# A change to a kernel

A Trainium2 kernel in raw Bass. Each change is traced through the code before it is run; then its result is given, and at the end why.

## The inputs

From the reference program:

~~~python
D_MODEL = 1024
BATCH = 1
SEQ = 128
DEPTH = 2
DEC_BATCH = 1
DEC_SEQ = 512
PAST_LEN = 256
GRID_W = 64
HEAD_DIM = 64
W_A = D_MODEL // 4
W_B = D_MODEL // 2
W_C = D_MODEL - W_A - W_B
H_A = W_A // HEAD_DIM
HD_A = HEAD_DIM
RWKV_DECAY_LORA = 64
RWKV_ICLR_LORA = 64
RWKV_GATE_LORA = 128
DECAY_SCALE = 0.606531
H_B = W_B // HEAD_DIM
DV = HEAD_DIM
DK = HEAD_DIM // 2
ROPE_PAIRS = DK // 4
ROPE_BASE = 10000.0
Q_BLOCK = 128
LRU_BW = HEAD_DIM
LRU_BLOCKS = W_C // LRU_BW
CONV_W = 4
CONV_LEFT = 2
LRU_C = 8.0
PEER_HEADS = 8
PEER_N_KEYS = 128
PEER_TOPK = 16
PEER_DQ = 256
N_EXPERTS = PEER_N_KEYS ** 2
PEER_BLOCK = 128
D_IN = 3 * W_A + 3 * W_B + 2 * W_C
SPLIT_POINTS = (W_A, 2 * W_A, 3 * W_A, 3 * W_A + W_B, 3 * W_A + 2 * W_B, 3 * W_A + 3 * W_B, 3 * W_A + 3 * W_B + W_C)
RMS_EPS = 1e-6
GN_EPS = 64e-5
kernel_name = 'hybrid_diffusion_rwkv7_diffattn_rglru_peer_step'
~~~

The reference program's inputs, by name, type and shape:

~~~text
x_prompt: float32 [1, 128, 1024]
x_sample: float32 [1, 512, 1024]
c: float32 [1, 1024]
cache_k: float32 [1, 2, 8, 256, 64]
cache_v: float32 [1, 2, 8, 256, 64]
state_rwkv: float32 [1, 2, 2, 4, 64, 64]
state_lru: float32 [1, 2, 2, 256]
c_ctx: float32 [1024]
mod_w: float32 [2, 1024, 6144]
mod_b: float32 [2, 6144]
norm1_g: float32 [2, 1024]
norm2_g: float32 [2, 1024]
w_in: float32 [2, 1024, 2816]
w_out: float32 [2, 1024, 1024]
rwkv_w0: float32 [2, 2, 256]
rwkv_wA: float32 [2, 2, 1024, 64]
rwkv_wB: float32 [2, 2, 64, 256]
rwkv_a0: float32 [2, 2, 256]
rwkv_aA: float32 [2, 2, 1024, 64]
rwkv_aB: float32 [2, 2, 64, 256]
rwkv_gA: float32 [2, 1024, 128]
rwkv_gB: float32 [2, 128, 256]
rwkv_kk: float32 [2, 256]
rwkv_ka: float32 [2, 256]
rwkv_rk: float32 [2, 4, 64]
rwkv_ln_g: float32 [2, 256]
diff_lq1: float32 [2, 32]
diff_lk1: float32 [2, 32]
diff_lq2: float32 [2, 32]
diff_lk2: float32 [2, 32]
diff_subln_g: float32 [2, 64]
lru_conv_w: float32 [2, 4, 256]
lru_conv_b: float32 [2, 256]
lru_wa: float32 [2, 2, 4, 64, 64]
lru_ba: float32 [2, 2, 256]
lru_wx: float32 [2, 2, 4, 64, 64]
lru_bx: float32 [2, 2, 256]
lru_lambda: float32 [2, 2, 256]
peer_wq: float32 [2, 1024, 2048]
peer_keys: float32 [2, 8, 2, 128, 128]
peer_u: float32 [2, 16384, 1024]
peer_v: float32 [2, 16384, 1024]
final_norm_g: float32 [1024]
~~~

## The kernel

This version passes the check below. Parts that the changes do not touch are left out, as marked.

~~~python
from contextlib import ExitStack
import numpy as np
import concourse.bass as bass
from concourse import mybir
F32 = mybir.dt.float32
U32 = mybir.dt.uint32
F32R = mybir.dt.float32r
BF16 = mybir.dt.bfloat16
ALU = mybir.AluOpType
ACT = mybir.ActivationFunctionType
AX = mybir.AxisListType
P = 128
D = 1024
DEPTH = 2
NS = 512
NPR = 128
NT = NS + NPR
TILES = NT // P
PAST = 256
GRID_W = 64
KC = D // P
HD = 64
# ... lines 23 to 26 left out
DK = 32
CC = 2
DECAY_SCALE = 0.606531
CH = 64
PH = 8
TOPK = 16
NKEY = 128
# ... lines 34 to 42 left out
CI = {}
# ... lines 44 to 48 left out
NKEEP = 4 * P
VI = {}
# ... lines 51 to 57 stand in the diff
class Counter:
    def __init__(self, eng, sem):
        self.eng, self.sem, self.n = eng, sem, 0
    def did(self, inst):
        inst.then_inc(self.sem, 1)
        self.n += 1
    def wait(self):
        self.eng.wait_ge(self.sem, self.n)
    def then(self, inst):
        self.did(inst)
        self.wait()
class Program:
    def __init__(self, nc, ctx, dram):
        self.nc, self.ctx, self.dram = nc, ctx, dram
        self.sems = []
        self.n = 0
    def sem(self, name):
        s = self.phase.enter_context(self.nc.semaphore(name))
# ... lines 76 to 88 stand in the diff
                        b += 1
                    pool.sem_clear(range(a, b))
        self.phase.close()
    def sb(self, st, name, shape, dt=F32):
        self.n += 1
        return st.enter_context(self.nc.sbuf_tensor(f"{name}_{self.n}", shape, dt))
def load_stage(g, l):
    nc, d = g.nc, g.dram
    loaded, done, ex = g.sem("vectors_loaded"), g.sem("lambda_steps"), g.sem("lambda_exps")
    sp, lam_exp = g.sem("softplus_steps"), g.sem("lru_lambda_exp")
    vec = g.vec
    def v(name, a=0, b=None):
        at, w = VI[name]
        return vec[:, at + a:at + (w if b is None else b)]
    g.v = v
    with nc.Block() as block:
        @block.sync
        def _(sync):
            sync.dma_start(vec[:, :], d["vecs"][l]).then_inc(loaded, 16)
        @block.vector
        def _(ve):
            c = Counter(ve, done)
            ve.wait_ge(loaded, 16)
            lq = v("lq").rearrange("p (a k) -> p a k", a=4)
# ... lines 113 to 117 left out
            c.then(ve.tensor_tensor(g.lam[:, 0:1], g.lam[:, 0:1], v("laminit"), ALU.add))
            c.then(ve.tensor_scalar(g.lam[:, 1:2], g.lam[:, 0:1], -1.0, None, ALU.mult))
            c.then(ve.tensor_scalar(g.lam[:, 2:3], v("laminit"), -1.0, 1.0, ALU.mult, ALU.add))
# ... lines 121 to 125 left out
        def _(act):
            c = Counter(act, sp)
            act.wait_ge(loaded, 16)
            act.wait_ge(done, 4)
            nc.scalar.activation(g.tiny[:, 2:4], g.tiny[:, 0:2], ACT.Exp).then_inc(ex, 1)
            nc.scalar.activation(g.nsp2[:, :], v("lam"), ACT.Exp, scale=-1.0).then_inc(lam_exp, 1)
            act.wait_ge(lam_exp, 1)
            c.did(nc.scalar.activation(g.nsp[:, :], g.nsp2[:, :], ACT.Ln, bias=1.0))
def split3(pe, out, lhs, rhs, start=True, stop=True):
    pe.matmul(out, lhs[1], rhs[0], start=start, stop=False)
    pe.matmul(out, lhs[0], rhs[1], start=False, stop=False)
    return pe.matmul(out, lhs[0], rhs[0], start=False, stop=stop)
def halves(ap):
    return ap.rearrange("p (h n) -> p h n", n=H2)
def gemm(g, name, weights, n_out, R, SR, rhs, take, source, prefetch=None):
# ... lines 141 to 144 left out
        before = source(st)
        raw = g.sb(st, f"{name}_raw", [P, R, KC, P])
        hi = g.sb(st, f"{name}_hi", [P, SR, KC, P], F32R)
        lo = g.sb(st, f"{name}_lo", [P, SR, KC, P], F32R)
        @block.sync
        def _(sync):
            sync.sem_inc(w_lo, R)
            if prefetch is not None:
                prefetch(sync)
            with sync.Fori(0, n_out // R) as i:
                for j in range(R):
                    sync.wait_ge(w_lo, i * R + (j + 1))
                    sync.dma_start(raw[:, j, :, :], weights(i * R + j)).then_inc(w_in[j], 16)
# ... lines 158 to 181 left out
            def column(i, j):
                pe.wait_ge(w_lo, i * R + (j + 1 + R))
                pe.wait_ge(taken, i * R + (j + 1))
                for h in range(2):
                    for kc in range(KC):
                        mm = chunk(j, h, kc)
                mm.then_inc(ready, 1)
# ... lines 189 to 204 left out
            def low(i, j):
                i, j = i + j // R, j % R
                ve.wait_ge(w_hi, i * R + (j + 1))
                s = j % SR
                ve.tensor_tensor(lo[:, s, :, :], raw[:, j, :, :], hi[:, s, :, :].bitcast(F32), ALU.subtract).then_inc(w_lo, 1)
            def turn(i, last):
                for j in range(R):
                    ve.wait_ge(ready, i * R + (j + 1 + SR))
                    take(ve, i * R + j, g.ps[:, 2 * j:2 * j + 2, 0:H2]).then_inc(taken, 1)
                    if not (last and j + SR >= R):
                        low(i, j + SR)
# ... lines 216 to 228 left out
    def __init__(self, g, st, weights, out, n):
        self.g, self.weights, self.out, self.n = g, weights, out, n
        self.ring = g.sb(st, "mod_ring", [P, 2, KC, MP])
        self.rows = g.sb(st, "mod_rows", [P, 2, MP])
        self.w_in = [g.sem(f"mod_w_loaded{i}") for i in range(2)]
        self.summed, self.row, self.turned, self.taken = (g.sem(f"mod_{x}") for x in ("summed", "row_taken", "transposed", "columns_taken"))
# ... lines 235 to 243 left out
        for kc in range(KC):
# ... lines 245 to 248 left out
    def turn(self, pe, i):
        pe.wait_ge(self.row, i + 1)
        if i >= 1:
            pe.wait_ge(self.taken, i)
        for c in range(MP // P):
            mm = pe.matmul(self.g.ps[:, 7, 2 * c:2 * c + 2], self.rows[:, i % 2, c * P:(c + 1) * P], self.g.groups[:, :],
                           start=True, stop=True)
        mm.then_inc(self.turned, 1)
# ... lines 257 to 277 left out
    loaded, silu, padded, grouped = (g.sem(f"cond_{x}") for x in ("loaded", "silu", "padded", "groups_ready"))
# ... lines 279 to 281 left out
        def _(sync):
            sync.dma_start(g.keep[:, :], d["consts"][:, 0:NKEEP]).then_inc(loaded, 16)
            sync.dma_start(g.cond[:, :, :], d["cond"]).then_inc(loaded, 16)
            mod.load(sync, range(DEPTH * NEARLY))
            sync.dma_start(g.xT[:, :, :], d["x"]).then_inc(loaded, 16)
            sync.wait_ge(loaded, 48)
        @block.vector
        def _(ve):
            ve.memset(g.scond[:, :, :], 0.0).then_inc(padded, 1)
            ve.wait_ge(loaded, 32)
            ve.tensor_reduce(g.groups[:, :], g.ident.rearrange("p (j m) -> p m j", m=MG)[:, 0:2, :], AX.X, ALU.add).then_inc(grouped, 1)
        @block.scalar
        def _(act):
            act.wait_ge(loaded, 32)
            act.wait_ge(padded, 1)
            nc.scalar.activation(g.scond[:, :, 0:2], g.cond[:, :, :], ACT.Silu).then_inc(silu, 1)
            for i in range(DEPTH * NEARLY + 1):
                mod.on_scalar(act, i)
        @block.tensor
        def _(pe):
            pe.wait_ge(silu, 1)
            pe.wait_ge(grouped, 1)
            for i in range(DEPTH * NEARLY + 1):
                mod.on_tensor(pe, i)
def mod_shifts(g, c, products, first, n, norm):
    v, ve = g.v, c.eng
# ... lines 308 to 313 left out
    steps = g.sem("mod_steps")
    with g.nc.Block() as block:
        @block.vector
        def _(ve):
            mod_shifts(g, Counter(ve, steps), g.modE[:, bass.ds(l * 2 * KC, 2 * KC), :], 0, 2 * KC, (0, "n1", 1))
def norm_programs(g, st, name, out, gain, shift, low=None):
    nc = g.nc
    sq_ready, sum_ready, r_ready, steps = (g.sem(f"{name}_{x}") for x in ("squared", "summed", "root", "steps"))
# ... lines 322 to 327 left out
        for kc in range(KC):
# ... lines 329 to 336 left out
        for kc in range(KC):
# ... lines 338 to 346 left out
        for kc in range(KC):
# ... lines 348 to 359 left out
        for kc in range(KC):
# ... lines 361 to 371 left out
    high, low = g.sem(f"{name}_high"), g.sem(f"{name}_low")
    def highs(act, chunks):
        for kc in chunks:
            nc.scalar.activation(hi[:, kc, :], src[:, kc, :], ACT.Copy).then_inc(high, 1)
    def lows(ve, chunks):
        for kc in chunks:
            ve.wait_ge(high, kc + 1)
            ve.tensor_tensor(lo[:, kc, :], src[:, kc, :], hi[:, kc, :].bitcast(F32), ALU.subtract).then_inc(low, 1)
    first, rest = range(KC // 2), range(KC // 2, KC)
# ... lines 381 to 393 left out
        hi = g.sb(st, "wvh", [P, 2, KC, VP], F32R)
        lo = g.sb(st, "wvl", [P, 2, KC, VP], F32R)
        @block.sync
        def _(sync):
            for c in range(NP):
                if c:
                    sync.wait_ge(w_lo, c)
                sync.dma_start(raw[:, :, :], d["w_v"][l, :, :, c * VP:(c + 1) * VP]).then_inc(w_in, 16)
        @block.scalar
        def _(act):
            for c in range(NP):
                act.wait_ge(w_in, 16 * (c + 1))
                if c >= 2:
                    act.wait_ge(ready, TILES * (c - 1))
                nc.scalar.activation(hi[:, c % 2, :, :], raw[:, :, :], ACT.Copy).then_inc(w_hi, 1)
# ... lines 409 to 422 left out
            def low(c):
                ve.wait_ge(w_hi, c + 1)
                ve.tensor_tensor(lo[:, c % 2, :, :], raw[:, :, :], hi[:, c % 2, :, :].bitcast(F32), ALU.subtract).then_inc(w_lo, 1)
# ... lines 426 to 436 left out
    loaded, out_done = g.sem("rope_consts_loaded"), g.sem("cache_stored")
# ... lines 438 to 443 left out
        at = CI["cos"][0]
# ... lines 445 to 456 left out
        def _(pe):
            pe.wait_ge(loaded, 64)
            for c in range(8):
                if c >= 2:
                    pe.wait_ge(sind, c - 1)
                pe.matmul(g.ps[:, c % 2, :], perm[:, :], g.proj[:, Q0 + c, 0:NS], start=True, stop=True).then_inc(rot, 1)
        @block.gpsimd
        def _(pool):
            pool.wait_ge(loaded, 64)
            for c in range(8):
                if c >= 2:
                    pool.wait_ge(added, c - 1)
                pool.tensor_tensor(tmp[:, 0, c % 2, :], g.proj[:, Q0 + c, 0:NS], cs[:, 0, :], ALU.mult).then_inc(cosd, 1)
# ... lines 470 to 480 left out
def head_sums(g, pe, src, ready, done, n_chunks=CA, first_bank=0):
# ... lines 482 to 488 left out
    sq, sums, steps, logs, roots = (g.sem(f"subln_{x}") for x in ("squared", "summed", "steps", "logs", "roots"))
# ... lines 490 to 502 left out
        def _(pe):
            head_sums(g, pe, lambda c: s[:, c, :], sq, sums, n_chunks=CB)
# ... lines 505 to 517 left out
    steps, agates, scans, out_st, gel = (g.sem(f"lru_{x}") for x in ("steps", "a_steps", "scans", "stored", "gelu"))
# ... lines 519 to 531 left out
        last = g.sb(st, "last", [P, 2, CC])
        @block.gpsimd
        def _(pool):
            pool.memset(w[:, :, :, :, :], 0.0).then_inc(zero, 1)
# ... lines 536 to 642 left out
    loaded, first, zs, z_tk = (g.sem(f"rwkv_{x}") for x in ("lora_loaded", "lora_in", "lora_summed", "lora_taken"))
# ... lines 644 to 655 left out
        def _(sync):
            sync.dma_start(wb[:, :, :], d["rwkv_B"][l]).then_inc(loaded, 16)
            sync.dma_start(gb[:, :], d["rwkv_gB"][l]).then_inc(loaded, 16)
            sync.dma_start(sc[:, :, :], d["consts"][:, CI["scanF"][0]:CI["scanF"][0] + 2 * NT]).then_inc(loaded, 16)
# ... lines 660 to 770 left out
def mix_stage(g, l, keep):
# ... lines 772 to 774 left out
    loaded, zeroed, stored, own, final = (g.sem(f"scan_{x}") for x in ("loaded", "zeroed", "stored", "steps", "final_states"))
    local, tok_ready, tok_taken = (g.sem(x) for x in ("local_outputs", "token_products", "token_products_taken"))
    s_ready, m_ready, e_done, r_ready, scaled = (
        g.sem(x) for x in ("scores_ready", "row_max_ready", "exps_ready", "weights_ready", "second_scaled"))
    comb, t_ready = g.sem("probs_combined"), g.sem("probs_transposed")
    pt_ready, o_ready, o_taken = g.sem("probsT_ready"), g.sem("attn_out_ready"), g.sem("attn_out_taken")
    A, B, C, W, S = 0, 1, 2, 3, 4
    OUT = CA * P
    with ExitStack() as st, nc.Block() as block:
        mask = g.sb(st, "mask", [P, 2, 2 * CH])
        low = g.sb(st, "low", [P, 3, CH])
# ... lines 786 to 800 left out
        sm = g.sb(st, "sm", [P, 2, 4])
# ... lines 802 to 1017 left out
        def _(ve):
            o = Counter(ve, own)
            def take(step, dr, name, products):
# ... lines 1021 to 1044 left out
                else:
# ... lines 1046 to 1052 left out
                    else:
# ... lines 1054 to 1056 left out
                        for c in range(CA):
                            last = ve.scalar_tensor_tensor(sz[:, dr, c, :], szt[:, c, :], pc[:, dr, c, ch:ch + 1],
# ... lines 1059 to 1061 left out
                        if i == 1:
                            out = g.outT[:, 0:CA, t * P:(t + 1) * P]
                            ve.wait_ge(local, products)
                            for bank in (A, B):
                                o.wait()
                                last = ve.tensor_tensor(out, out, g.ps[:, bank, OUT:OUT + CA * P].rearrange("p (c n) -> p c n", c=CA),
# ... lines 1068 to 1113 left out
def rwkv_finish(g, keep):
    nc, v = g.nc, g.v
    ar, gt, pc = keep
    sb_, ss, steps, sq, roots = (g.sem(f"rwkv_out_{x}") for x in ("bonus_in", "summed", "steps", "squared", "roots"))
    taken, logs = g.sem("rwkv_out_taken"), g.sem("rwkv_out_logs")
    with ExitStack() as st, nc.Block() as block:
# ... lines 1120 to 1146 left out
        def _(ve):
            k = Counter(ve, steps)
            flat = lambda n: g.flat[:, 1024 * (n % 4):1024 * (n % 4) + NT]
# ... lines 1150 to 1166 left out
def residual_take(g, part):
    def take(ve, oc, sums):
        for a, b in ((0, H2), (H2, NS), (NS, NT)):
            c, h = int(a >= NS), a // H2
            x = g.xT[:, bass.ds(oc, 1), a:b]
            i = ve.scalar_tensor_tensor(x, sums[:, h:h + 1, a - h * H2:b - h * H2], g.modT[:, bass.ds(part * KC + oc, 1), c], x,
                                        ALU.mult, ALU.add)
# ... lines 1174 to 1187 stand in the diff
    def load(self, sync, n, slot, first=False):
        if not first:
            sync.wait_ge(self.u_lo, n - 1)
        sync.dma_start(self.u[:, slot, :, :], self.g.dram["peer_u"][self.l, n]).then_inc(self.u_in[slot], 16)
    def u_high(self, act, n, slot, times, first=False):
        act.wait_ge(self.u_in[slot], times * 16)
        if not first:
            act.wait_ge(self.h_ready, n - 1)
        self.g.nc.scalar.activation(self.u2[0][:, slot, :, :], self.u[:, slot, :, :], ACT.Copy).then_inc(self.u_hi, 1)
    def u_low(self, ve, n, slot):
# ... lines 1198 to 1217 stand in the diff
        self.gelu(act, n, slot).then_inc(self.h_taken, 1)
# ... lines 1219 to 1225 stand in the diff
    lists = g.sem("sel_lists_done")
    NC = 2 * PH
    TAIL = P - TOPK // 2
    with ExitStack() as st, nc.Block() as block:
# ... lines 1230 to 1238 left out
        hi = g.sb(st, "hi", [P, 2, PH, TOPK], U32)
# ... lines 1240 to 1243 left out
        res = g.sb(st, "res", [P, 3, PH, TOPK])
        sm = g.sb(st, "sm", [P, 2, PH])
# ... lines 1246 to 1248 left out
        def _(sync):
            for n in range(IN_SELECT):
                hid.load(sync, n + 2, n % 2)
                hid.spill(sync, n, n % 2)
        @block.tensor
        def _(pe):
            def scores(t):
                if t >= 1:
                    pe.wait_ge(sc_taken, t)
# ... lines 1258 to 1264 stand in the diff
                pe.wait_ge(out_ready, t + 1)
                if t + 1 < TILES:
# ... lines 1267 to 1281 left out
        def _(act):
            def scores(t):
                act.wait_ge(sc_ready, t + 1)
                if t >= 1:
                    act.wait_ge(lists, t)
# ... lines 1287 to 1293 stand in the diff
            for t in range(TILES):
                for p, n in blocks(t):
# ... lines 1296 to 1306 left out
        def _(ve):
            k = Counter(ve, steps)
            def low(t, p):
                for q, n in blocks(t):
                    if q == p:
                        hid.u_low(ve, n + 2, n % 2)
# ... lines 1313 to 1335 left out
            for t in range(TILES):
# ... lines 1337 to 1382 left out
                for c in range(2):
                    k.did(ve.tensor_reduce(res[:, c, :, :], oh[:, c, :, :, :].rearrange("p m k h -> p h k m"), AX.X, ALU.add))
# ... lines 1385 to 1410 stand in the diff
        stage = g.sb(st, "stage", [P, 2, NKEY, GT_N])
        NO = GT_N // OCT
        def turns(eng, body):
            with eng.Fori(0, TG // 2 - 1) as i:
                for q in range(2):
                    body(i * 2 + q, q, i, False)
            for q in range(2):
                body(TG - 2 + q, q, TG // 2 - 1, True)
        @block.vector
# ... lines 1420 to 1431 stand in the diff
                keys = iota[:, :, :].unsqueeze(1).broadcast_to(dims)
# ... lines 1433 to 1435 left out
                for o in range(NO):
# ... lines 1437 to 1442 left out
                    for part in range(PARTS):
                        done = ve.tensor_tensor(oa[:, o % 2, part, :, :, :], ea[:, o % 2, :, :, :], col(2 + part, o), ALU.mult)
# ... lines 1445 to 1447 left out
        def _(pe):
            def tile(t, q, i, last):
                n, slot = t + (N0 + 1), 1 - q
                for o in range(NO):
# ... lines 1452 to 1454 left out
                    for m in range(OCT):
                        at = (4 + m // 4, (m % 4) * P)
# ... lines 1457 to 1461 left out
                    if not (last and q == 1):
# ... lines 1463 to 1469 stand in the diff
            turns(pe, tile)
        @block.scalar
        def _(act):
            act.sem_inc(taken, 1)
            act.sem_inc(store[0], 16)
# ... lines 1475 to 1485 left out
        def _(sync):
            def tile(t, q, i, last):
# ... lines 1488 to 1490 left out
                sync.wait_ge(taken, t * NO + (NO + 1))
                sync.dma_start(d["gates"][:, :, bass.ds(t, 1), :],
                               stage[:, q, :, :].rearrange("p (g b) n -> p g (b n)", b=GB).unsqueeze(2)).then_inc(store[q], 16)
# ... lines 1494 to 1523 stand in the diff
                sync.dma_start(v[:, b, :], d["peer_v"][l, :, bass.ds((i * GB + (2 * c + b)) * D, D)]).then_inc(v_in[b], 16)
            def load_gates(i):
                sync.dma_start(gw[:, :, :, :].rearrange("p t b n -> p (t b n)"),
                               d["gates"][:, bass.ds(i, 1), :, :].rearrange("p g t m -> p (g t m)")).then_inc(g_in, 16)
            def load_spilled(i, b):
                sync.dma_start(ha[:, b, :], d["hidden"][:, bass.ds(i * 2 + b, 1), :].rearrange("p o n -> p (o n)")).then_inc(s_in[b], 16)
            def turn(i, spilled, more):
# ... lines 1531 to 1553 left out
            with sync.Fori(0, LAST - 1) as i:
                turn(i, True, True)
            turn(LAST - 1, True, False)
# ... lines 1557 to 1562 stand in the diff
            def output(i, c):
                pe.wait_ge(v_lo, i * GB + (2 * c + 2))
                pe.wait_ge(w_lo, i * GB + (2 * c + 2 + 2))
                for n in range(YN):
                    t, half = divmod(n, 2)
                    m = c * YN + n
                    pe.wait_ge(y_taken, i * (2 * YN) + (m + 1))
                    for b in range(2):
                        j = 2 * c + b
# ... lines 1572 to 1582 stand in the diff
                act.wait_ge(v_in[b], i * 32 + 16 * (c + 1))
                nc.scalar.activation(v2[0][:, 2 * c + b, :], v[:, b, :], ACT.Copy).then_inc(v_hi, 1)
            def w_high(i, c, b):
                act.wait_ge(weighed, i * GB + (2 * c + b + 1))
                h = ha if c == 0 else hh
                nc.scalar.activation(w2[0][:, 2 * c + b, :], h[:, b, :], ACT.Copy).then_inc(w_hi, 1)
            def turn(i, last):
# ... lines 1590 to 1596 left out
                if not last:
                    for b in range(2):
                        hid.u_high(act, i * 2 + (AHEAD + 2 + b), b, i + (AHEAD // 2 + 2))
                    act.wait_ge(y_ready, i * (2 * YN) + 2 * YN)
                    for b in range(2):
                        v_high(i + 1, 0, b)
# ... lines 1603 to 1614 stand in the diff
                ve.wait_ge(v_hi, i * GB + (2 * c + b + 1))
# ... lines 1616 to 1624 left out
            def w_low(i, c, b):
                ve.wait_ge(w_hi, i * GB + (2 * c + b + 1))
                h = ha if c == 0 else hh
                ve.tensor_tensor(w2[1][:, 2 * c + b, :], h[:, b, :], w2[0][:, 2 * c + b, :].bitcast(F32), ALU.subtract).then_inc(w_lo, 1)
            def take(i, c, *groups):
                for n in groups:
                    t, half = divmod(n, 2)
                    m = c * YN + n
# ... lines 1633 to 1644 stand in the diff
                if not last:
                    hid.u_low(ve, i * 2 + (AHEAD + 2), 0)
# ... lines 1647 to 1660 stand in the diff
                if not last:
                    weigh(i + 1, 0, 1)
                take(i, 1, 6)
                if not last:
                    w_low(i + 1, 0, 0)
# ... lines 1666 to 1672 stand in the diff
            ve.sem_inc(w_lo, 2)
            for b in range(2):
                weigh(0, 0, b)
            for b in range(2):
# ... lines 1677 to 1695 stand in the diff
            for t in range(TILES):
                ve.wait_ge(tr, t + 1)
                c = int(t == TILES - 1)
                for kc in range(KC):
                    at = 1024 * (t % 4) + kc * P
# ... lines 1701 to 1703 left out
def build(nc, dram):
    ctx = ExitStack()
    with ctx:
        g = Program(nc, ctx, dram)
        g.ps = ctx.enter_context(nc.psum_tensor("ps", [P, 8, 512], F32))
        g.flat = g.ps[:, :, :].rearrange("p b n -> p (b n)")
        g.xT = g.sb(ctx, "xT", [P, KC, NT])
        g.keep = g.sb(ctx, "keep", [P, NKEEP])
        g.ident, g.ones, g.bones, g.iota = (g.keep[:, i * P:(i + 1) * P] for i in range(4))
# ... lines 1713 to 1729 left out
        with nc.Fori(0, DEPTH) as l:
# ... lines 1731 to 1737 left out
                    g.h2 = [g.sb(s2, f"h{x}", [P, KC, NT], F32R) for x in ("hi", "lo")]
# ... lines 1739 to 1753 left out
                    out2 = [g.sb(s2, f"out{x}", [P, KC, NT], F32R) for x in ("hi", "lo")]
                    gemm(g, "wout", lambda oc: dram["w_out"][l, oc], KC, 4, 2, out2, residual_take(g, 2),
                         lambda st: split_programs(g, "out", g.outT, *out2))
            g.end()
            g.begin()
# ... lines 1759 to 1764 stand in the diff
                        kt = g.sb(s3, "kt", [P, 2 * PH, P])
                        keys_loaded = g.sem("sel_keys_loaded")
                        qT = g.sb(s3, "qT", [P, 2 * PH, NT])
                        def prefetch(sync):
                            sync.dma_start(kt[:, :, :], dram["peer_keys"][l]).then_inc(keys_loaded, 16)
                            hid.load(sync, 0, 0, first=True)
                            hid.load(sync, 1, 1, first=True)
                        gemm(g, "query", lambda oc: dram["peer_wq"][l, oc], 2 * PH, 4, 2, g.h2,
# ... lines 1773 to 1783 stand in the diff
        with ExitStack() as s1:
            out = g.sb(s1, "out", [P, KC, NT])
            with ExitStack() as s2, nc.Block() as block:
                final = norm_programs(g, s2, "final", out, lambda kc, c: g.v("final", kc, kc + 1), None)
                @block.scalar
                def _(act):
                    final["scalar_first"](act)
                    final["scalar"](act)
# ... lines 1792 to 1795 left out
                def _(sync):
                    sync.dma_start(dram["y"], out[:, :, :]).then_inc(y_out, 16)
                    sync.wait_ge(y_out, 16)
def constants():
# ... lines 1800 to 1806 left out
    tok = np.arange(NS)
# ... lines 1808 to 1821 left out
    return np.concatenate([np.asarray(parts[k], np.float32) for k in CI], axis=1)
def kernel(**inputs):
# ... lines 1824 to 1826 left out
    L = DEPTH
    def chunks(x):
# ... lines 1829 to 1837 left out
    cols = {
# ... lines 1839 to 1843 left out
        "ba": vec(w["lru_ba"].reshape(L, -1)), "bx": vec(w["lru_bx"].reshape(L, -1)), "lam": vec(w["lru_lambda"].reshape(L, -1)),
        "lq": np.broadcast_to(np.concatenate([w[f"diff_{n}"] for n in ("lq1", "lk1", "lq2", "lk2")], 1)[:, None, :], (L, P, 4 * DK)),
# ... lines 1846 to 1851 stand in the diff
    blocks = [GB * q + b for half in ((0, 1), (2, 3)) for q in range(NG) for b in half]
    mod_w = w["mod_w"].reshape(L, KC, P, NM, MP)
    arrays = {
# ... lines 1855 to 1868 left out
        "lru_w": lru.transpose(0, 1, 4, 5, 2, 3, 6),
        "peer_wq": chunks(w["peer_wq"]),
# ... lines 1871 to 1876 stand in the diff
    dram = {k: nc.dram_tensor(k, a.shape, F32, kind="ExternalInput").ap() for k, a in arrays.items()}
    outs = {
        "y": (P, KC, NT), "new_k": (L, P, CB, NPR), "new_v": (L, P, 512),
        "new_rwkv": (L, 2, HD, 2, CA, HD), "new_lru": (L, P, 2, CC),
# ... lines 1881 to 1888 stand in the diff
    return (
# ... lines 1890 to 1895 left out
~~~

## The check

Each version is built for the chip and then run in the instruction-level simulator with its race detector on. The run must end, and the outputs must be finite and agree with the reference within bounds. A version can fail by a data race, a semaphore race, a deadlock, NaN or inf, wrong values, a read of memory that it has not written, or a refusal by the build. The simulator fills memory that was never written with NaN and refuses most reads of bytes that still belong to an earlier tile.

## Change 1, to the kernel above

~~~diff
--- before.py
+++ after.py
@@ -51,7 +51,7 @@
 _at = 0
 for _n, _w in (("mod_b", 48), ("n1", 8), ("n2", 8), ("w0", 4), ("a0", 4), ("kk", 2), ("ka", 2), ("rk", 2),
                ("lng", 2), ("sub", 1), ("convw", 8), ("convb", 2), ("ba", 4), ("bx", 4), ("lam", 4),
-               ("lq", 4 * DK), ("laminit", 1), ("final", 8), ("h0", 4)):
+               ("lq", 4 * DK), ("laminit", 1), ("final", 8), ("h0", 4), ("rows", 1)):
     VI[_n] = (_at, _w)
     _at += _w
 NVEC = _at
@@ -76,13 +76,15 @@
         self.sems.append(s)
         return s
     def begin(self):
-        self.phase, self.sems = ExitStack(), []
+        self.phase, self.sems, self.gathers = ExitStack(), [], []
     def end(self):
         nums = sorted(s.num for s in self.sems)
         runs = [n for n in nums if n - 1 not in nums]
         with self.nc.Block() as block:
             @block.gpsimd
             def _(pool):
+                for x in self.gathers:
+                    pool.dma_reset(range(x.num, x.num + 1))
                 for a in runs:
                     b = a
                     while b in nums:
@@ -1174,14 +1176,16 @@
         return i
     return take
 AHEAD = 64
-PER_TILE = 9
-IN_SELECT = 44
+PER_TILE = 10
+IN_SELECT = 48
+ND = NS
+ORDER = [TILES - 1, *range(TILES - 1)]
 class HiddenAhead:
     def __init__(self, g, st, l):
         self.g, self.l = g, l
         self.u = g.sb(st, "u", [P, 2, KC, P])
         self.u2 = [g.sb(st, f"u{x}", [P, 2, KC, P], F32R) for x in ("hi", "lo")]
-        self.hh = g.sb(st, "hh", [P, 2, NT])
+        self.hh = g.sb(st, "hh", [P, 2, ND])
         self.u_in = [g.sem(f"u_loaded{i}") for i in range(2)]
         self.spilled = [g.sem(f"hidden_stored{i}") for i in range(2)]
         self.u_hi, self.u_lo, self.h_ready, self.h_taken = (g.sem(f"exp_{x}") for x in ("u_high", "u_low", "h_ready", "h_taken"))
@@ -1198,20 +1202,19 @@
         ve.wait_ge(self.u_hi, n + 1)
         ve.tensor_tensor(self.u2[1][:, slot, :, :], self.u[:, slot, :, :], self.u2[0][:, slot, :, :].bitcast(F32),
                          ALU.subtract).then_inc(self.u_lo, 1)
-    def products(self, pe, slot, h):
-        for kc in range(KC):
-            mm = split3(pe, self.g.ps[:, 2 * slot + h, 0:H2], [x[:, slot, kc, :] for x in self.u2],
-                        [x[:, kc, h * H2:(h + 1) * H2] for x in self.g.h2], start=(kc == 0), stop=(kc == KC - 1))
+    def products(self, pe, slot, chunks):
+        for kc in chunks:
+            mm = split3(pe, self.g.ps[:, slot, :], [x[:, slot, kc, :] for x in self.u2],
+                        [x[:, kc, 0:ND] for x in self.g.h2], start=(kc == 0), stop=(kc == KC - 1))
         return mm
     def hidden(self, pe, n, slot, first=False):
         pe.wait_ge(self.u_lo, n + 1)
         if not first:
             pe.wait_ge(self.h_taken, n - 1)
-        self.products(pe, slot, 0)
-        self.products(pe, slot, 1).then_inc(self.h_ready, 1)
+        self.products(pe, slot, range(KC)).then_inc(self.h_ready, 1)
     def gelu(self, act, n, slot):
         act.wait_ge(self.h_ready, n + 1)
-        return self.g.nc.scalar.activation(halves(self.hh[:, slot, :]), self.g.ps[:, 2 * slot:2 * slot + 2, 0:H2], ACT.Gelu)
+        return self.g.nc.scalar.activation(self.hh[:, slot, :], self.g.ps[:, slot, :], ACT.Gelu)
     def gelu_to_spill(self, act, n, slot, times, first=False):
         if not first:
             act.wait_ge(self.spilled[slot], times * 16)
@@ -1219,7 +1222,16 @@
     def spill(self, sync, n, slot):
         sync.wait_ge(self.h_taken, n + 1)
         sync.dma_start(self.g.dram["hidden"][:, bass.ds(n, 1), :], self.hh[:, slot, :].unsqueeze(1)).then_inc(self.spilled[slot], 16)
-def select_stage(g, l, qT, sel, kt, loaded, hid):
+class Gathered:
+    def __init__(self, g, st):
+        self.rows_u = g.sb(st, "rows_u", [P, P], U32)
+        self.rows_v = g.sb(st, "rows_v", [P, P], U32)
+        self.share = g.sb(st, "share", [P, P])
+        self.act = g.sb(st, "act", [P, P])
+    def row_numbers(self, ve, k, rows, first, second, base):
+        k.then(ve.scalar_tensor_tensor(self.act[:, :], first, float(NKEY), second, ALU.mult, ALU.add))
+        k.did(ve.tensor_scalar(rows[:, :], self.act[:, :], base, None, ALU.add))
+def select_stage(g, l, qT, sel, kt, loaded, hid, own):
     nc, d = g.nc, g.dram
     sc_ready, sc_taken, steps = (g.sem(f"sel_{x}") for x in ("scores_ready", "scores_taken", "steps"))
     dif, ex, out_ready, tr, tr_tk = (g.sem(f"sel_{x}") for x in ("differences", "exps", "selected", "transposed", "transposes_taken"))
@@ -1258,7 +1270,7 @@
                 if t >= 2:
                     pe.wait_ge(tr_tk, t - 1)
                 for i in range(NC):
-                    mm = pe.matmul(g.ps[:, 4 + i // 4, (i % 4) * P:(i % 4 + 1) * P], qT[:, i, t * P:(t + 1) * P], kt[:, i, :],
+                    mm = pe.matmul(g.ps[:, 4 + i // 4, (i % 4) * P:(i % 4 + 1) * P], qT[:, i, ORDER[t] * P:(ORDER[t] + 1) * P], kt[:, i, :],
                                    start=True, stop=True)
                 mm.then_inc(sc_ready, 1)
             def turned(t):
@@ -1287,7 +1299,7 @@
                 nc.scalar.activation(s[:, :, :], g.flat[:, NC * P:2 * NC * P], ACT.Copy).then_inc(sc_taken, 1)
             def selected(t):
                 act.wait_ge(tr, t + 1)
-                nc.scalar.activation(sel[:, :, t * P:(t + 1) * P], g.ps[:, 4, 0:3 * P], ACT.Copy).then_inc(tr_tk, 1)
+                nc.scalar.activation(sel[:, :, ORDER[t] * P:(ORDER[t] + 1) * P], g.ps[:, 4, 0:3 * P], ACT.Copy).then_inc(tr_tk, 1)
             hid.u_high(act, 0, 0, 1, first=True)
             hid.u_high(act, 1, 1, 1, first=True)
             scores(0)
@@ -1385,26 +1397,31 @@
                     if c == 0:
                         low(t, 7)
                 k.then(ve.reciprocal(sm[:, 1, :], sm[:, 0, :]))
-                ve.tensor_tensor(res[:, 2, :, :], res[:, 2, :, :], sm[:, 1, :].unsqueeze(2).broadcast_to([P, PH, TOPK]),
-                                 ALU.mult).then_inc(out_ready, 1)
+                each = sm[:, 1, :].unsqueeze(2).broadcast_to([P, PH, TOPK])
+                if ORDER[t] == TILES - 1:
+                    flat = [res[:, c, :, :].rearrange("p h k -> p (h k)") for c in range(2)]
+                    own.row_numbers(ve, k, own.rows_u, *flat, g.v("rows"))
+                    k.then(ve.tensor_tensor(own.share[:, :].rearrange("p (h k) -> p h k", h=PH), res[:, 2, :, :], each, ALU.mult))
+                ve.tensor_tensor(res[:, 2, :, :], res[:, 2, :, :], each, ALU.mult).then_inc(out_ready, 1)
                 low(t, 8)
+                low(t, 9)
 GT_N = 32
-TG = NT // GT_N
+TG = ND // GT_N
 GB = 4
 NG = NKEY // GB
 H2 = NT // 2
 OCT = 16
 DUO = 2
 PARTS = 3
-def gates_stage(g, l, sel, hid, store):
+def gates_stage(g, l, sel, hid, store, own):
     nc, d = g.nc, g.dram
     b_ready, a_ready, mm_ready, taken = (g.sem(f"gate_{x}") for x in ("b_onehots", "a_onehots", "products", "taken"))
     a_eq, steps = g.sem("gate_a_equal"), g.sem("gate_steps")
     N0 = IN_SELECT
     with ExitStack() as st, nc.Block() as block:
         iota = g.sb(st, "iota_tokens", [P, NKEY, DUO], BF16)
-        s16 = g.sb(st, "sel16", [P, 2 + PARTS, NT], BF16)
-        rest = g.sb(st, "rest", [P, 2, NT])
+        s16 = g.sb(st, "sel16", [P, 2 + PARTS, ND], BF16)
+        rest = g.sb(st, "rest", [P, 2, ND])
         ea = g.sb(st, "ea", [P, 2, OCT // DUO, NKEY, DUO], BF16)
         oa = g.sb(st, "oa", [P, 2, PARTS, OCT // DUO, NKEY, DUO], BF16)
         ob = g.sb(st, "ob", [P, 2, OCT // DUO, NKEY, DUO], BF16)
@@ -1420,12 +1437,13 @@
         def _(ve):
             k = Counter(ve, steps)
             k.did(ve.tensor_copy(iota[:, :, :], g.iota.unsqueeze(2).broadcast_to([P, NKEY, DUO])))
-            k.did(ve.tensor_copy(s16[:, 0:3, :], sel[:, :, :]))
+            k.did(ve.tensor_copy(s16[:, 0:3, :], sel[:, :, 0:ND]))
             k.wait()
             for i in range(1, PARTS):
-                last = sel[:, 2, :] if i == 1 else rest[:, 0, :]
+                last = sel[:, 2, 0:ND] if i == 1 else rest[:, 0, :]
                 k.then(ve.tensor_tensor(rest[:, i - 1, :], last, s16[:, 1 + i, :], ALU.subtract))
                 k.then(ve.tensor_copy(s16[:, 2 + i, :], rest[:, i - 1, :]))
+            own.row_numbers(ve, k, own.rows_v, sel[:, 0, ND:NT], sel[:, 1, ND:NT], g.v("rows"))
             ve.sem_inc(mm_ready, 2)
             def tile(t, q, i, last):
                 dims = [P, OCT // DUO, NKEY, DUO]
@@ -1463,7 +1481,7 @@
                         if o == 0:
                             pe.wait_ge(hid.u_lo, n + 1)
                             pe.wait_ge(hid.h_taken, n - 1)
-                        half = hid.products(pe, slot, o)
+                        half = hid.products(pe, slot, range(o * KC // NO, (o + 1) * KC // NO))
                         if o == NO - 1:
                             half.then_inc(hid.h_ready, 1)
             hid.hidden(pe, N0, 0)
@@ -1494,30 +1512,65 @@
             hid.load(sync, N0 + 2, 0)
             hid.load(sync, N0 + 3, 1)
             turns(sync, tile)
-def experts_stage(g, l, acc, hid, gates_stored):
+RING = 6
+HEAD = 8
+PER_TURN = 6
+FIRST_V = (P - HEAD) // PER_TURN + 1
+STEPS = 32
+GROUPS = P // STEPS
+STEPS_PER_TURN = 3
+WIN = 2 * STEPS - 1
+def experts_stage(g, l, acc, hid, gates_stored, own):
     nc, d = g.nc, g.dram
-    YN = 2 * TILES
+    YN = 2 * (ND // P)
     v_in = [g.sem(f"v_loaded{i}") for i in range(2)]
     s_in = [g.sem(f"spill_loaded{i}") for i in range(2)]
     g_in = g.sem("gates_loaded")
     v_hi, v_lo, weighed, w_hi, w_lo, y_ready, y_taken = (
         g.sem(f"exp_{x}") for x in ("v_high", "v_low", "weighed", "w_high", "w_low", "y_ready", "y_taken"))
+    row_in = [g.sem(f"row_gathered{i}") for i in range(RING)]
+    g.gathers += row_in
+    turned_h, tok_ready, dots, acted, shared, turned_w, w_ready, zeros, cols, steps = (
+        g.sem(f"own_{x}") for x in ("h_turned", "h_ready", "dots", "acts_ready", "acts_weighed", "acts_turned", "acts_moved",
+                                    "windows_zeroed", "columns_set", "values_added"))
     hh = hid.hh
     with ExitStack() as st, nc.Block() as block:
         v = g.sb(st, "v", [P, 2, D])
         gw = g.sb(st, "gw", [P, TG, GB, GT_N])
-        ha = g.sb(st, "ha", [P, 2, NT])
+        ha = g.sb(st, "ha", [P, 2, ND])
         v2 = [g.sb(st, f"v{x}", [P, GB, D], F32R) for x in ("hi", "lo")]
-        w2 = [g.sb(st, f"w{x}", [P, GB, NT], F32R) for x in ("hi", "lo")]
+        w2 = [g.sb(st, f"w{x}", [P, GB, ND], F32R) for x in ("hi", "lo")]
+        tok = g.sb(st, "htok", [P, D])
+        ring = g.sb(st, "ring", [P, RING, D])
+        wt = own.act
+        windows = tok[:, 0:STEPS_PER_TURN * GROUPS * WIN]
+        win = windows.rearrange("p (r j n) -> p r j n", r=STEPS_PER_TURN, j=GROUPS)
         LAST = NG - 1
         def stores_done(eng):
             for q in range(2):
                 eng.wait_ge(gates_stored[q], 16 * (TG // 2 + 1))
                 eng.wait_ge(hid.spilled[q], 16 * (AHEAD // 2))
-        def turns(eng, turn):
-            with eng.Fori(0, LAST) as i:
-                turn(i, False)
-            turn(LAST, True)
+        def token(n):
+            return n % GROUPS * STEPS + n // GROUPS
+        def steps_of(i):
+            return range((i - FIRST_V) * STEPS_PER_TURN, min((i - FIRST_V + 1) * STEPS_PER_TURN, STEPS))
+        @block.gpsimd
+        def _(pool):
+            stores_done(pool)
+            u_rows = d["peer_u_rows"]
+            v_rows = d["peer_v"].rearrange("l i (j d) -> (l i j) d", d=D)
+            for m in range(2 * P):
+                if m < P:
+                    if m >= RING:
+                        pool.wait_ge(dots, m - RING + 1)
+                    table, rows = u_rows, own.rows_u[:, m:m + 1]
+                else:
+                    if m - RING < P:
+                        pool.wait_ge(dots, m - RING + 1)
+                    else:
+                        pool.wait_ge(steps, (m - RING - P) // GROUPS + 1)
+                    table, rows = v_rows, own.rows_v[:, token(m - P):token(m - P) + 1]
+                pool.indirect_dma_start(ring[:, m % RING, :], None, table, bass.IndirectOffsetOnAxis(rows, 0)).then_inc(row_in[m % RING], 16)
         @block.sync
         def _(sync):
             def load_v(i, c, b):
@@ -1557,6 +1610,12 @@
             turn(LAST, False, False)
         @block.tensor
         def _(pe):
+            def tokens_first():
+                for kc in range(KC):
+                    for j, x in enumerate(g.h2):
+                        mm = pe.matmul(g.flat[:, 1024 + kc * P:1024 + (kc + 1) * P], x[:, kc, ND:NT].bitcast(F32), g.ident,
+                                       start=(j == 0), stop=(j == 1))
+                mm.then_inc(turned_h, 1)
             def hidden(i):
                 for b in range(2):
                     hid.hidden(pe, i * 2 + (AHEAD + b), b)
@@ -1572,11 +1631,34 @@
                         mm = split3(pe, g.ps[:, 4 + m % 4, :], [x[:, j, t * P:(t + 1) * P] for x in w2],
                                     [x[:, j, half * 512:(half + 1) * 512] for x in v2], start=(b == 0), stop=(b == 1))
                     mm.then_inc(y_ready, 1)
-            def turn(i, last):
+            def values(s):
+                pe.wait_ge(cols, s + 1)
+                for j in range(GROUPS):
+                    m = P + s * GROUPS + j
+                    pe.wait_ge(row_in[m % RING], 16 * (m // RING + 1))
+                for half in range(2):
+                    for j in range(GROUPS):
+                        m = P + s * GROUPS + j
+                        mm = pe.matmul(g.ps[j * STEPS:(j + 1) * STEPS, 2 + half, :],
+                                       win[:, s % STEPS_PER_TURN, j, STEPS - 1 - s:WIN - s],
+                                       ring[:, m % RING, half * 512:(half + 1) * 512],
+                                       start=(s == 0), stop=(s == STEPS - 1), skip_group_check=True)
+                mm.then_inc(steps, 1)
+            def turn(i):
                 hidden(i)
                 output(i, 0)
                 output(i, 1)
-            turns(pe, turn)
+            tokens_first()
+            with pe.Fori(0, FIRST_V) as i:
+                turn(i)
+            pe.wait_ge(shared, 1)
+            pe.transpose(g.ps[:, 2, 0:P], own.act[:, :], g.ident).then_inc(turned_w, 1)
+            for i in range(FIRST_V, NG):
+                mine = list(steps_of(i))
+                for k, stage in enumerate((lambda: hidden(i), lambda: output(i, 0), lambda: output(i, 1))):
+                    stage()
+                    for s in mine[k:k + 1]:
+                        values(s)
         @block.scalar
         def _(act):
             def v_high(i, c, b):
@@ -1603,12 +1685,23 @@
                     for b in range(2):
                         w_high(i + 1, 0, b)
             act.sem_inc(y_ready, YN)
+            act.wait_ge(turned_h, 1)
+            nc.scalar.activation(tok[:, :], g.flat[:, 1024:2048], ACT.Copy).then_inc(tok_ready, 1)
             stores_done(act)
             for b in range(2):
                 v_high(0, 0, b)
             for b in range(2):
                 w_high(0, 0, b)
-            turns(act, turn)
+            with act.Fori(0, FIRST_V - 1) as i:
+                turn(i, False)
+            act.wait_ge(dots, P)
+            nc.scalar.activation(own.act[:, :], own.act[:, :], ACT.Gelu).then_inc(acted, 1)
+            turn(FIRST_V - 1, False)
+            act.wait_ge(turned_w, 1)
+            nc.scalar.activation(wt[:, :], g.ps[:, 2, 0:P], ACT.Copy).then_inc(w_ready, 1)
+            with act.Fori(FIRST_V, LAST) as i:
+                turn(i, False)
+            turn(LAST, True)
         @block.vector
         def _(ve):
             def v_low(i, c, b):
@@ -1633,12 +1726,33 @@
                     ve.wait_ge(y_ready, i * (2 * YN) + (m + 1 + YN))
                     a = acc[:, t, half * 512:(half + 1) * 512]
                     ve.tensor_tensor(a, a, g.ps[:, 4 + m % 4, :], ALU.add).then_inc(y_taken, 1)
-            def turn(i, last):
+            def dot(column, slot, times):
+                ve.wait_ge(row_in[slot], times * 16)
+                x = ring[:, slot, :]
+                ve.scalar_tensor_tensor(x, x, 1.0, tok[:, :], ALU.mult, ALU.mult,
+                                        accum_out=own.act[:, column]).then_inc(dots, 1)
+            def column(s):
+                if s >= STEPS_PER_TURN:
+                    ve.wait_ge(steps, s - STEPS_PER_TURN + 1)
+                ve.tensor_copy(win[:, s % STEPS_PER_TURN, :, STEPS - 1],
+                               wt[:, :].rearrange("p (j s) -> p j s", s=STEPS)[:, :, s]).then_inc(cols, 1)
+            def turn(i, last, dotted, mine):
+                def dotting(*which):
+                    for q in which if dotted else ():
+                        m = HEAD + q
+                        dot(bass.ds(i * PER_TURN + m, 1), m % RING, i + (m // RING + 1))
                 v_low(i, 1, 0)
                 v_low(i, 1, 1)
+                for s in mine[:2]:
+                    column(s)
+                dotting(0, 1)
                 weigh(i, 1, 0)
+                dotting(2)
                 w_low(i, 1, 0)
+                dotting(3)
                 weigh(i, 1, 1)
+                for s in mine[2:]:
+                    column(s)
                 take(i, 0, 0)
                 w_low(i, 1, 1)
                 take(i, 0, 1, 2)
@@ -1647,14 +1761,17 @@
                 take(i, 0, 3, 4)
                 if not last:
                     hid.u_low(ve, i * 2 + (AHEAD + 3), 1)
-                take(i, 0, 5, 6, 7, 8, 9)
+                take(i, 0, 5, 6)
+                dotting(4)
+                take(i, 0, 7)
                 take(i, 1, 0, 1)
                 if not last:
                     v_low(i + 1, 0, 0)
-                take(i, 1, 2, 3)
+                take(i, 1, 2)
                 if not last:
                     v_low(i + 1, 0, 1)
-                take(i, 1, 4)
+                take(i, 1, 3, 4)
+                dotting(5)
                 if not last:
                     weigh(i + 1, 0, 0)
                 take(i, 1, 5)
@@ -1666,7 +1783,6 @@
                 take(i, 1, 7)
                 if not last:
                     w_low(i + 1, 0, 1)
-                take(i, 1, 8, 9)
             stores_done(ve)
             ve.memset(acc[:, :, :], 0.0).then_inc(y_taken, 4)
             ve.wait_ge(y_taken, 4)
@@ -1677,19 +1793,39 @@
                 v_low(0, 0, b)
             for b in range(2):
                 w_low(0, 0, b)
-            turns(ve, turn)
+            ve.wait_ge(tok_ready, 1)
+            for m in range(HEAD):
+                dot(slice(m, m + 1), m % RING, m // RING + 1)
+            with ve.Fori(0, FIRST_V - 1) as i:
+                turn(i, False, True, ())
+            ve.wait_ge(acted, 1)
+            ve.tensor_tensor(own.act[:, :], own.act[:, :], own.share[:, :], ALU.mult).then_inc(shared, 1)
+            ve.wait_ge(dots, P)
+            ve.memset(windows, 0.0).then_inc(zeros, 1)
+            turn(FIRST_V - 1, False, False, ())
+            ve.wait_ge(zeros, 1)
+            ve.wait_ge(w_ready, 1)
+            for i in range(FIRST_V, NG):
+                turn(i, i == LAST, False, list(steps_of(i)))
 def fold_stage(g, acc):
     nc = g.nc
-    tr, tk = g.sem("fold_transposed"), g.sem("fold_taken")
-    with nc.Block() as block:
+    tr, tk, moved = g.sem("fold_transposed"), g.sem("fold_taken"), g.sem("fold_gathered_moved")
+    with ExitStack() as st, nc.Block() as block:
+        last = g.sb(st, "last", [P, D])
+        @block.scalar
+        def _(act):
+            nc.scalar.activation(last[:, :], g.flat[:, 2 * 512:2 * 512 + D], ACT.Copy).then_inc(moved, 1)
         @block.tensor
         def _(pe):
             for t in range(TILES):
                 if t >= 4:
                     pe.wait_ge(tk, t - 3)
+                if t == 1:
+                    pe.wait_ge(moved, 1)
                 for kc in range(KC):
                     at = 1024 * (t % 4) + kc * P
-                    mm = pe.transpose(g.flat[:, at:at + P], acc[:, t, kc * P:(kc + 1) * P], g.ident)
+                    src = acc[:, t, kc * P:(kc + 1) * P] if t < TILES - 1 else last[:, kc * P:(kc + 1) * P]
+                    mm = pe.transpose(g.flat[:, at:at + P], src, g.ident)
                 mm.then_inc(tr, 1)
         @block.vector
         def _(ve):
@@ -1759,6 +1895,7 @@
             with ExitStack() as s1:
                 g.h2 = [g.sb(s1, f"h{x}", [P, KC, NT], F32R) for x in ("hi", "lo")]
                 hid = HiddenAhead(g, s1, l)
+                own = Gathered(g, s1)
                 with ExitStack() as s2:
                     sel = g.sb(s2, "sel", [P, 3, NT])
                     with ExitStack() as s3:
@@ -1773,11 +1910,11 @@
                              lambda ve, oc, sums: ve.tensor_copy(qT[:, bass.ds(oc, 1), :].rearrange("p o (h n) -> p (o h) n", n=H2), sums),
                              lambda st: norm_programs(g, st, "norm2", g.h2[0], lambda kc, c: g.gain[:, 1, kc, c:c + 1],
                                                       lambda kc, c: g.modT[:, 3 * KC + kc, c:c + 1], low=g.h2[1]), prefetch)
-                        select_stage(g, l, qT, sel, kt, keys_loaded, hid)
+                        select_stage(g, l, qT, sel, kt, keys_loaded, hid, own)
                     gates_stored = [g.sem(f"gate_stored{i}") for i in range(2)]
-                    gates_stage(g, l, sel, hid, gates_stored)
-                acc = g.sb(s1, "acc", [P, TILES, D])
-                experts_stage(g, l, acc, hid, gates_stored)
+                    gates_stage(g, l, sel, hid, gates_stored, own)
+                acc = g.sb(s1, "acc", [P, ND // P, D])
+                experts_stage(g, l, acc, hid, gates_stored, own)
                 fold_stage(g, acc)
             g.end()
         g.begin()
@@ -1846,6 +1983,7 @@
         "laminit": np.broadcast_to(lam_init[:, None, None], (L, P, 1)),
         "final": np.broadcast_to(w["final_norm_g"].reshape(1, KC, P).transpose(0, 2, 1), (L, P, KC)),
         "h0": vec(w["state_lru"][0].reshape(L, -1)),
+        "rows": np.broadcast_to(np.arange(L, dtype=np.float32)[:, None, None] * NKEY * NKEY, (L, P, 1)),
     }
     x = np.concatenate([w["x_sample"][0], w["x_prompt"][0]], 0)
     lru = np.stack([w["lru_wa"], w["lru_wx"]], 1).reshape(L, 2, 2, CC, 2, HD, HD)
@@ -1871,6 +2009,7 @@
         "peer_keys": w["peer_keys"].reshape(L, 2 * PH, NKEY, P).transpose(0, 3, 1, 2),
         "peer_u": w["peer_u"].reshape(L, NKEY, NKEY, KC, P).transpose(0, 2, 4, 3, 1)[:, blocks],
         "peer_v": w["peer_v"].reshape(L, NKEY, NKEY * D),
+        "peer_u_rows": w["peer_u"].reshape(L * NKEY * NKEY, D),
     }
     arrays = {k: np.ascontiguousarray(a) for k, a in arrays.items()}
     nc = bacc.Bacc("TRN2", target_bir_lowering=False, num_devices=1)
@@ -1881,8 +2020,8 @@
     }
     for k, s in outs.items():
         dram[k] = nc.dram_tensor(k, s, F32, kind="ExternalOutput").ap()
-    dram["gates"] = nc.dram_tensor("gates", (P, NG, NT // GT_N, GB * GT_N), F32, kind="Internal").ap()
-    dram["hidden"] = nc.dram_tensor("hidden", (P, AHEAD, NT), F32, kind="Internal").ap()
+    dram["gates"] = nc.dram_tensor("gates", (P, NG, TG, GB * GT_N), F32, kind="Internal").ap()
+    dram["hidden"] = nc.dram_tensor("hidden", (P, AHEAD, ND), F32, kind="Internal").ap()
     build(nc, dram)
     r = run_bass_kernel_spmd(nc, [arrays], core_ids=[0]).results[0]
     y = r["y"].transpose(2, 1, 0).reshape(NT, D)
~~~

### Trace

1. Hunks in order.
- `VI` gains `("rows", 1)`; `begin` and `end` handle `gathers` with `dma_reset`.
- `PER_TILE` 9→10, `IN_SELECT` 44→48, `ND = 512`, `ORDER = [4,0,1,2,3]`.
- `HiddenAhead`: `hh` holds 512 tokens; `products`, `hidden` and `gelu` use one bank per slot (0, 1).
- `Gathered`: `rows_u`, `rows_v`, `share`, `act`.
- Select: `qT` and `sel` go by `ORDER[t]`; row numbers, share, `low(t, 9)`.
- Gates: `TG` 20→16, 512 tokens, `rows_v`, chunked products.
- Experts: `YN` 10→8, Pool gathers into `ring` (6 slots), `dot`s, Gelu, transpose, windows, `values` into banks 2 and 3; turn loops split at `FIRST_V`.
- Fold: bank 2/3 copy to `last`. Build: `own`, smaller `acc`. Host: `rows`, `peer_u_rows`, smaller `gates` and `hidden`.

2. Block counts. Select covers n = 0..47; ten per tile over five tiles give 50 places, so the last tile has n = 40..47 (p = 0..7). Gates computes `hid.hidden(pe, N0, 0)`, n = 48, then n = t+49. With t = 0..15 and the last skipped by `if not (last and q == 1)`, n ends at 63 = AHEAD-1. Spills are 32 per slot, matching `16 * (AHEAD // 2)`. Gate stores: 8 per slot plus the initial 16 give `16 * (TG // 2 + 1)` = 144. The body of `blocks` is left out; the printed `low` covers p = 7, 8, 9.

3. `products` in gates: NO = 32/16 = 2, chunks 0..3 then 4..7. `start=(kc == 0)` only in the first half, `stop` in the last. Gate matmuls between them use `4 + m // 4`, i.e. banks 4..7. Can they clear the half-built group's bits? The Trainium skill's PSUM page confines a first matmul's clearing to its own bank, and banks 0 and 1 stay apart. Width 512 fp32 is exactly one bank.

4. Row numbers. `res[:, 0]` and `res[:, 1]` come from `k.did` reduces; `k.then(ve.reciprocal(...))` follows and waits for them all. `act = first*128 + second` is waited, then `rows = act + base`; the largest value, 32767, is exact in fp32. `share` is written by `k.then`, before `res[:, 2]` is scaled in place. `ORDER[0] = 4`, so this runs at t = 0. In gates, `rows_v` reads `sel[..., ND:NT]`, which `selected(0)` wrote. Scratch `act` is free by then.

5. Token rows. `tokens_first` makes `out[token, d]` with stationary `x[:, kc, ND:NT]` and moving `ident`, hi then lo. Each 128-column group finishes before the next `start` clears the bank. ACT copies flat 1024:2048 after `turned_h`; DVE waits for `tok_ready`.

6. Ring, first phase. FIRST_V = 120//6 + 1 = 21. HEAD gives m = 0..7; turns 0..19 give 8+6i+q, the last being 8+114+5 = 127. The total is 128. The slot is `m % 6` with 6i dropping out. The times for q=0 are i+2 (8//6+1), for q=4 i+3 (12//6+1); i = 19, q = 5: m = 127, 127//6+1 = 22 = 19+3. Gather m waits `dots >= m-5`, so dot m-6 finished, including its in-place write. One semaphore per slot, never two DMAs in flight on it.

7. Ring, second phase. m = 128..133 wait dots 123..128. m = 134 waits steps ≥ 1: its slot held n = 0, read by step 0. m = 255: n = 121 was there, 121//4+1 = 31, step 30. Does step s starve for its fourth row? Row 4s+3 needs n = 4s-3 released, a member of step s-1. No cycle there. PE waits `16 * (m // RING + 1)` for each of the four rows.

8. Handover. After turn 19, ACT waits `dots` 128 and does Gelu. DVE waits `acted`, multiplies by `share`, waits `dots`, clears `windows` (an alias of `tok`, 3·4·63 = 756 of 1024 columns), and runs turn 20. PE runs turns 0..20, then waits `shared`, transposes, increments `turned_w`. ACT runs turn 20, then waits `turned_w`; DVE waits `w_ready` after turn 20. Is there a circle? PE's turn 20 needs only ACT's and DVE's turn 20, which both precede their waits. The overwrite of `own.act` by `wt` follows PE's read through `turned_w`.

9. Windows. `column(s)` sets column 31 of region s%3 after steps ≥ s-2, so step s-3 has finished reading. The stationary slice 31-s : 63-s has 32 columns, and column 31 falls at s. The output row is 32j+s, and `token(4s+j)` = 32j+s: the row list, the weight and the output agree. s = 31 reads 0:32, inside the region.

10. Banks 2 and 3. `start=(s == 0)` is given once for each j and half. Would j = 1's start wipe j = 0's bits? The output quadrants differ, and the skill's PSUM page gives clearing and setting per bank × quadrant. Each start partition, 0/32/64/96, is a legal column tile. The transpose result in bank 2 was read by ACT before `w_ready`, then `cols`, so step 0 may overwrite it.

11. Deadlock in turns 21..31. `steps_of` gives 3 each and 30, 31 at the end. For i = 22 (3, 4, 5): DVE's `column(3)` and `column(4)` need steps 1 and 2, from turn 21's `values(0)`, `values(1)`; the latter sits after `output(21, 0)`, whose takes are all in turn 21. `column(5)` needs `values(3)`, placed after `hidden(22)`; `hidden` needs `u_lo` and `h_taken` of the turn before. `output(22, 0)` stands after `values(3)`, and DVE's first take after all columns. No circle.

12. Output counts. PE waits `y_taken >= 16i+m+1` with 4 preloaded: bank 4 + m%4 is freed by take m-4. Takes wait `16i+m+1+8` with `y_ready` preloaded 8. The takes list 0..7 for each c, in order. ACT's wait of 16i+16 means `output(i, 0)` is complete.

13. Fold. ACT copies banks 2 and 3; PE's t = 0 writes banks 0 and 1, t = 1 waits `moved`, t = 4 reads `last` after that and after `tk` ≥ 1. `acc` is read for t < 4 only. The stage before ends with its Block, as every stage handover here does; the last `values` increment has no named waiter, so that boundary carries the order.

14. Space in experts, bytes: xT 20480, keep 2048, vec 980, h2 40960, u 8192, u2 16384, hh 4096, own 2048, acc 16384, v 8192, gw 8192, ha 4096, v2 32768, w2 16384, tok 4096, ring 24576. Total 209876 against about 212,800. About 2,900 bytes remain for the persistent small tensors in left-out lines (cond, modulation columns, tiny values); the named ones are tens to hundreds of bytes each. It cannot be fully formed, but looks to fit.

15. Loose ends. `dma_reset` before `sem_clear` runs on Pool after the phase's gathers were all waited on by PE or DVE. Its semantics the Trainium skill does not say. `peer_v` flattened `(l i j) d` and `peer_u_rows` share the numbering l·16384 + first·128 + second. The two SBUF inputs of `dot` start on partition 0.

16. Weighing: no printed line yields a fault. The riskiest new access is the gather into a ring slot that DVE or PE still reads, closed by `pool.wait_ge(steps, (m - RING - P) // GROUPS + 1)` and its `dots` twin. Remaining doubts are the space margin and builder rules for the gathers. The forecast is a pass.

Verdict before the run: it passes the check (chance of passing: 77 in 100).

### Result

The version failed with a data race.

~~~text
RaceCondition: Single-core race (core 0)
WRITE(htok_135) without proper synchronization with prior op READ(stage_126) that updates gate_stored1 to 144, but this WRITE only waited on gate_stored1 >= 128. The prior op is SDMA packets on HWDGE queue of SP (qSPDynamicHW) engines 0,1,2,3,4,5,6,7,8,9,10,11,12,13,14,15 (#234 on engine 0).
Prior Instruction I-12510 :  SP DMACopy wait:S[gate_taken]>=33 out=[dt.float32@gates_set+1920:[[2048, 4096], [1, 1], [1, 128]]] in=[dt.float32@stage_126_set+4096:[[8192, 128], [128, 32], [1, 128]]] queue=qSPDynamicHW mode=Copy oob_is_err=True cce_op=AluOpType.bypass single_packet=False ant_dge_precooked=False  update:S[gate_stored1]+=16
Current Instruction I-16240 : ACT Activation wait:S[own_h_turned]>=1 out=[dt.float32@htok_135_set:[[1024, 128], [1, 1024]]] in=[dt.float32@ps_set+1024:[[4096, 128], [1, 1024]], 0, 1, 0] func=ActivationFunctionType.Copy  update:S[own_h_ready]++1
~~~

## Trying a fix

The prior instruction is the last gate store: `taken` >= 33 is `t * NO + (NO + 1)` at t = 15, so SP reads `stage[:, 1]` and its DMA raises `gate_stored1` to 144. The current instruction is ACT's Copy into `tok`. `tok` is new and lies on bytes that `stage` held. The change puts the Copy before `stores_done(act)`, so only `own_h_turned` >= 1 stands in front of it, and ACT's last counted value is 128. PE's transposes say nothing of that store, and the end of the gates Block has not waited for it. The Copy needs `gate_stored1` at 16 * (16 // 2 + 1) = 144 first; the wait exists two lines too late. Pool and DVE call `stores_done` before their printed SBUF writes; PE writes only PSUM.

~~~diff
--- before.py
+++ after.py
@@ -1686,7 +1686,7 @@
                         w_high(i + 1, 0, b)
             act.sem_inc(y_ready, YN)
+            stores_done(act)
             act.wait_ge(turned_h, 1)
             nc.scalar.activation(tok[:, :], g.flat[:, 1024:2048], ACT.Copy).then_inc(tok_ready, 1)
-            stores_done(act)
             for b in range(2):
                 v_high(0, 0, b)
~~~

ACT now counts 144 on both gate semaphores and 512 on both spill semaphores before it writes `tok`, so the late read of `stage` is ordered. No count, tile or space total changes. The awaited DMAs were issued in earlier stages, so no new circle arises; ACT made the same wait before. The remaining risk is a fault that this early stop hid: the gathers, `dma_reset`, the windows or `accum_out`. A pass is likelier than not. Chance of passing: 77 in 100.

The patched version passed the check.

The run confirms that `stores_done(act)` ahead of the Copy removes the reported race, and that the check finds no fault behind it; the patched version was not run on a chip. The patch cures the fault. Its wait also covers the spill stores, which the message does not name, but ACT already made the whole wait before its next work. That the spills were issued in an earlier stage is likely, as it rests on left-out lines.

## Why change 1 failed

The deciding rule is that a wait on a DMA's semaphore covers all its reads of SBUF only at the full count. The Trainium skill's DMA page states that only the full count means that all data has landed, and the message applies this. Before the change, `stores_done(act)` came right after `act.sem_inc(y_ready, YN)`, ahead of ACT's first write in the stage. A chip can be harmed: token values could reach `gates` in place of gate weights, depending on timing.

The trace in hindsight. Step 5 went wrong. It closed the Copy with "ACT copies flat 1024:2048 after `turned_h`", which covers only the PSUM source. Who had last used the bytes of the destination `tok` was never asked. The diff does not print the addresses, but it pointed to the question: the two added ACT lines stand directly above `stores_done(act)`, a wait for outstanding SP stores. Step 2 had even computed 144, but used it only to check the total, not to see which accesses come before that wait.

Step 13 let a Block's end order the handover to fold. For the PE writes there no run reports anything against it, but the gates Block's end does not cover the SP store still in flight, which is the hole here. Step 16's "no printed line yields a fault" falls with step 5.

Step 11 is false in one place: `column(5)` waits for `steps` ≥ 3, met after `values(2)` at the end of turn 21, not after `values(3)`. No circle results, and the patched version ran to its end. The recounted space sum of 209876 bytes holds.

To carry over. When a new write goes to SBUF that an earlier tile may have held, check its source, and also that every earlier access to the destination's bytes is ordered before it. Where a DMA among them is ordered by its own semaphore, the wait must count that DMA in full and come before the write.
